# A change to a kernel

A Trainium2 kernel in raw Bass. Each change is traced through the code before it is run; then its result is given, and at the end why.

## The inputs

From the reference program:

~~~python
D_MODEL = 1024
BATCH = 1
SEQ = 256
DEPTH = 1
HEAD_DIM = 64
A_HEADS = 4
B_HEADS = 4
C_HEADS = 8
C_KV_HEADS = 2
A_W = A_HEADS * HEAD_DIM
B_W = B_HEADS * HEAD_DIM
C_QW = C_HEADS * HEAD_DIM
C_KVW = C_KV_HEADS * HEAD_DIM
N_BRANCH = 3
IN_SIZES = (A_W, A_W, A_W, B_W, B_W, B_W, B_HEADS, C_QW, C_KVW, C_KVW, D_MODEL, D_MODEL, D_MODEL)
IN_COLS = sum(IN_SIZES)
MOBA_BLOCK = 256
MOBA_TOPK = 3
Q_BLOCK = 128
WINDOW = 128
NUM_BUCKETS = 32
MAX_DISTANCE = 4096
D_FF = 2816
CONV_WIDTH = 3
EPS = 1e-6
NEG = -1e30
SCALE = HEAD_DIM ** -0.5
MEM_LEN = 256
D_MIX = D_MODEL
D_RWKV = D_MIX // 2
D_CONV = D_MIX - D_RWKV
RWKV_HEAD = 64
RWKV_HEADS = D_RWKV // RWKV_HEAD
CONV_WIDTH_2 = 31
DECAY_LORA = 64
AAA_LORA = 64
MV_LORA = 32
GATE_LORA = 128
XA_HEADS = 4
XA_HEAD_DIM = D_MODEL // XA_HEADS
D_FF_2 = -(-8 * D_MODEL // (3 * 256)) * 256
RMS_EPS = 1e-6
LN_EPS = 1e-5
GN_EPS = 64e-5
DECAY_SCALE = math.exp(-0.5)
N_RWKV_COLS = 3 * D_RWKV + DECAY_LORA + AAA_LORA + GATE_LORA
def setup_inputs(seed=0):
    out = dict(first_inputs(seed))
    for name, value in second_inputs(seed + 1).items():
        if name != "x":
            out[name + "_2"] = value
    return out
def setup_inputs(seed=0):
    import zlib
    import numpy as np
    out = dict(_drawn_inputs(seed))
    spreads = {}
    factors = {'sinks': 3.041, 'conv_b': 2.691, 'conv_ln_b_2': 4.463, 'k_k_2': 7.708, 'lnx_b_2': 5.841}
    for name, (base, spread) in spreads.items():
        noise = np.random.default_rng([zlib.crc32(name.encode()), seed]).standard_normal(out[name].shape)
        drawn = base * np.exp(spread * noise) if base else spread * noise
        out[name] = __import__('jax').numpy.asarray(drawn.astype(out[name].dtype))
    for name, factor in factors.items():
        out[name] = (out[name] * factor).astype(out[name].dtype)
    return out
~~~

## The kernel

This version passes the check below. Parts that the changes do not touch are left out, as marked.

~~~python
import math
from contextlib import ExitStack
import numpy as np
import concourse.bass as bass
from concourse import mybir
F32 = mybir.dt.float32
F32R = mybir.dt.float32r
ALU = mybir.AluOpType
ACT = mybir.ActivationFunctionType
AX = mybir.AxisListType
P = 128
T = 256
TT = T // P
D = 1024
KD = D // P
HD = 64
# ... lines 17 to 24 left out
CHUNK = 64
CHUNKS = T // CHUNK
TAPS = 31
NUM_BUCKETS = 32
BIAS_ROW = 384
RAW = 4
# ... lines 31 to 33 left out
STAGE_SLABS = (("qkv", 9), ("gates", 12), ("proj", 4), ("w_o", 4), ("up", 22), ("down", 11),
# ... lines 35 to 43 left out
FIRST_UNIT, _n = {}, 0
for _name, _count in STAGE_UNITS:
    FIRST_UNIT[_name] = _n
    _n += _count
UNIT_SIGNAL, _others = {}, 0
for _name, _count in STAGE_UNITS:
    for _i in range(_count):
# ... lines 51 to 54 left out
        if _slab is None:
            _others += 1
            UNIT_SIGNAL[FIRST_UNIT[_name] + _i] = ("out_ready", _others)
        else:
            UNIT_SIGNAL[FIRST_UNIT[_name] + _i] = ("slab_used", FIRST_SLAB[_name] + _slab + 1)
VEC_PARTS = (("ln1", 8), ("ln2", 8), ("g0", 8), ("g2", 8), ("g4", 8), ("mem_g", 8), ("mu", 14),
             ("tap", TAPS * 4), ("conv_b", 4), ("ln_g", 4), ("ln_b", 4), ("w0", 4), ("a0", 4),
             ("k_k", 4), ("k_a", 4), ("r_k", 4), ("lnx_g", 4), ("lnx_b", 4))
VEC, _n = {}, 0
for _name, _count in VEC_PARTS:
    VEC[_name] = _n
    _n += _count
VECS = _n
FILL = {"ln1": 0, "merged": 1, "ln2": 2, "g0": 3, "mem": 4, "mixed": 5, "g2": 6, "xa": 7, "g4": 8}
TRANSPOSED = ("ln1", "ln2", "g0", "mem", "g2", "g4")
STATS = {"ln1": 0, "ln2": 1, "ln_f": 2, "g0": 3, "mem": 4, "y1": 5, "g2": 6, "y3": 7, "g4": 8, "y5": 9}
# ... lines 71 to 76 stand in the diff
              ("incl_st", CHUNK), ("ident_st", CHUNK), ("scan", T), ("eps", 1), ("ln_eps", 1), ("gn_eps", 1),
              ("level0_t", CHUNK), *((f"level{i}", CHUNK) for i in range(LEVELS)),
              ("causal", 384), ("cum", 2 * P), ("turn", P))
# ... lines 80 to 84 left out
LATE_PARTS = (("ident32", 32), ("heads", 32), ("center", P), ("spread", 4 * P))
LATE_AT = _n = MASKS["causal"][0]
for _name, _count in LATE_PARTS:
# ... lines 88 to 94 stand in the diff
            *((f"{step}{c}", 4) for c in range(CHUNKS) for step in ("r", "u", "s")),
            ("gc", 10), ("gv", 128))
MEM_DONE, _n = {}, 0
# ... lines 98 to 101 left out
HEAD_GROUPS = (("A", 0), ("B", 4), ("C", 8), ("C", 12))
SEMAPHORES = (
# ... lines 104 to 107 left out
    "dve_step",
    "fb_split", "bias_ps_ready", "bias_row_ready", "z_ready", "e_ready",
    "log1p_ready", "neglog_ready", "cum_ready", "scores_ready", "scores_freed",
# ... lines 111 to 117 stand in the diff
    "feat_ready", "tok_ready", "tok_evac", "prod1_ready", "prod1_evac", "pvec_in", "fb_hi", "bonus_evac", "vb_ready",
    "z_mm", "l_mm", "z_st_ready", "tz_mm", "t_mm", "t_ready", "tt_ready",
    "mv_ready", "mv_evac", "r_mm", "r_evac", "u_mm", "u_evac", "s_mm", "s_ready", "y_mm", "y2_mm", "y2_evac", "ysum_ready",
# ... lines 121 to 126 left out
class Steps:
    def __init__(self, engine, semaphore):
        self.engine, self.semaphore, self.count, self.turn, self.per_turn = engine, semaphore, 0, None, 0
    def do(self, instruction):
        instruction.then_inc(self.semaphore, 1)
        self.count += 1
    def settle(self):
        if self.turn is None:
            self.engine.wait_ge(self.semaphore, self.count)
        else:
            self.engine.wait_ge(self.semaphore, self.turn * self.per_turn + self.count)
def build(nc, x_in, mem_in, weights, fb_w, pairs_vec, vec_in, rows_in, masks_in, late_in, onehot_in, table_in,
          row_small, lora_in, bias_scratch, out):
    with ExitStack() as ctx:
        def sb(name, shape, dt=F32, where=ctx):
            return where.enter_context(nc.sbuf_tensor(name, shape, dt))
        sems = {name: ctx.enter_context(nc.semaphore(name)) for name in SEMAPHORES}
        raw_in = [ctx.enter_context(nc.semaphore(f"raw_in_{s}")) for s in range(RAW)]
        out_freed = [sems["out_freed_0"], sems["out_freed_1"]]
        ps = ctx.enter_context(nc.psum_tensor("ps", [P, 8, 512], F32))
# ... lines 147 to 155 left out
        vec = sb("vec", [P, VECS])
# ... lines 157 to 162 left out
        def m(name):
            at, width = MASKS[name]
            return masks[:, at:at + width]
# ... lines 166 to 190 left out
        rw = sb("rw", [P, 12, 4 * T], F32, rwkv)
        glu = sb("glu", [P, 4, TAPS - 1 + T], F32, rwkv)
        cacc = sb("cacc", [P, 4, T], F32, rwkv)
        tok = sb("tok", [P, 3, TT, 512], F32, rwkv)
# ... lines 195 to 197 left out
        state = sb("state", [P, 2, 4, HD], F32, rwkv)
# ... lines 199 to 207 left out
        def mixed_tiles(i):
            if i == IN2["lora"]:
                return (wa[:, 0, :], 12), (wa[:, 1, :], 13)
            for name, mu in (("k", 4), ("r", 0), ("v", 8)):
                if i in IN2[name]:
                    t = 2 * IN2[name].index(i)
                    return (rt(name, t), mu + t), (rt(name, t + 1), mu + t + 1)
        lora_w = row_gain[:, :].rearrange("p (a n) -> p a n", a=2)
        SLOT = {"k": 0, "beta": 1, "a": 2, "P": 3, "w": 4, "Pinv": 5, "Pprev": 6, "tmp": 7, "r": 8,
                "kk": 9, "v": 10, "g": 11}
        def rwide(name):
            return rw[:, SLOT[name], :]
# ... lines 220 to 223 left out
        ru = rwide("Pprev").rearrange("p (a n) -> p a n", a=2)
        mv = rwide("Pinv").rearrange("p (a n) -> p a n", a=TT)
        LT = rwide("w").rearrange("p (u n) -> p u n", u=16)
        Z_st = glu[:, :, :].rearrange("p a n -> p (a n)")[:, 0:1024].rearrange("p (u n) -> p u n", u=16)
# ... lines 228 to 237 stand in the diff
        def banks(b, count):
            return ps[:, b:b + count, :].rearrange("p a n -> p (a n)")
        ident, ones_head, ones_all = m("ident"), m("ones_head"), m("ones_all")
        block = ctx.enter_context(nc.Block())
        @block.sync
        def _(sp):
# ... lines 244 to 252 left out
            with sp.Fori(0, turns) as turn:
                for s in range(RAW):
                    sp.wait_ge(sems["lo_ready"], turn * RAW + (s + 1))
                    src = weights[bass.ds(turn * RAW + (RAW + s), 1)].rearrange("a p n -> (a p) n")
                    sp.dma_start(raw[:, s, :], src).then_inc(raw_in[s], 16)
# ... lines 258 to 265 left out
        def _(pool):
            pool.dma_start(vec[:, :], vec_in).then_inc(sems["consts_in"], 16)
            for src, dst in ((fb_w, fbw[:, :]), (onehot_in, onehot[:, :, :]), (table_in, table[:, :]),
                             (row_small.partition_broadcast(P), small[:, :])):
                pool.dma_start(dst, src).then_inc(sems["small_in"], 16)
            def load_row_gain(n, free_after):
                if free_after:
# ... lines 273 to 278 stand in the diff
            pool.wait_ge(sems["bias_rows_out"], 32)
            for first, place, width in ((0, P, P), (P, 0, 2 * P)):
                src = bass.AP(bias_scratch.tensor, place, [[1, P], [BIAS_ROW, 12], [1, width]])
                pool.dma_start(bias[:, :, first:first + width], src).then_inc(sems["bias_in"], 16)
            pool.wait_ge(sems["x_ready"], X_READY["w_o"] + TT)
            pool.dma_start(pvec[:, :, :], pairs_vec).then_inc(sems["pvec_in"], 16)
# ... lines 285 to 291 stand in the diff
                    .then_inc(sems["taps_ready"], 1)
            pool.wait_ge(sems["x_ready"], X_READY["ln_f"] + TT)
            pool.dma_start(lora_w[:, :, :], lora_in).then_inc(sems["lora_in"], 16)
# ... lines 295 to 301 stand in the diff
                pool.wait_ge(sems["hi_ready"], n + 1)
                nc.gpsimd.tensor_tensor(w_lo[:, n % SPLIT, :], raw[:, n % RAW, :], w_hi[:, n % SPLIT, :].bitcast(F32),
                                        ALU.subtract).then_inc(sems["lo_ready"], 1)
# ... lines 305 to 307 left out
        def _(act):
            A = nc.scalar.activation
# ... lines 310 to 320 left out
            def sumsq(name, src, waits=None):
# ... lines 322 to 334 left out
            def fill_normed(name):
                z, col = TRANSPOSED.index(name), VEC["mem_g" if name == "mem" else name]
                for k in range(KD):
                    act.wait_ge(sems["xt_ready"], 4 * z + k // 2 + 1)
                    A(hT_hi[:, k, :], ps[:, transposed_bank(name, k), k % 2 * T:k % 2 * T + T], ACT.Copy,
                      scale=vec[:, col + k:col + k + 1]).then_inc(sems["hT_hi_ready"], 1)
            def unit(u, turn=0):
                signal, count = UNIT_SIGNAL[u]
                act.wait_ge(sems[signal], count + 4 * turn)
                return bank(u % 2)
            def evacuated(u, instruction):
                instruction.then_inc(out_freed[u % 2], 1)
            def wait_unit(u):
                act.wait_ge(out_freed[u % 2], u // 2 + 1)
# ... lines 349 to 361 left out
            for i, (dst, s) in enumerate(((0, scale), (2, 1.0), ("v", 0), (4, scale), (6, 1.0), ("v", 256),
                                          (8, scale), (10, scale), ("kv", 512))):
                splits(n0 + i + 1)
                src = unit(u0 + i).rearrange("p (a n) -> p a n", a=2)
# ... lines 366 to 377 left out
            def exps(g):
                act.wait_ge(sems["negmax_ready"], g + 1)
                for i in range(4):
                    for qt in range(TT):
                        s, e = (0, P) if qt == 0 else (P, 3 * P)
                        col = qt * 16 + 4 * g + i
                        A(sc[:, g % 2, i, s:e], sc[:, g % 2, i, s:e], ACT.Exp, bias=ast[:, 88 + col:89 + col],
                          accum_out=ast[:, 120 + col:121 + col]).then_inc(sems["probs_ready"], 1)
# ... lines 386 to 421 left out
            def up_pair(p, turn=0):
                n, u = FIRST_SLAB["up"] + 2 * p, FIRST_UNIT["up"] + 2 * p
                for s in range(2):
                    src = unit(u + s, turn)
                    if s == 0 and p >= 2:
                        act.wait_ge(sems["g_lo_ready"], p - 1 + 2 * turn)
                    for c in range(2):
                        col = 4 * (2 * s + c)
# ... lines 430 to 435 left out
                act.wait_ge(out_freed[u % 2], u // 2 + 1 + 2 * turn)
# ... lines 437 to 449 left out
            def mix_base(u, tiles):
                src = unit(u)
# ... lines 452 to 468 stand in the diff
                for t in range(4):
                    A(rt(name, t), banks(2 + 2 * j, 2)[:, t * T:(t + 1) * T], ACT.Sigmoid,
                      bias=vec[:, VEC[vec_name] + t:VEC[vec_name] + t + 1]).then_inc(sems["logw_ready"], 1)
            n0, u0 = FIRST_SLAB["in2"], FIRST_UNIT["in2"]
            for i in range(11):
                splits(n0 + i + 1)
                if i in IN2["gate"]:
                    half = IN2["gate"].index(i)
                    evacuated(u0 + i, A(rwide("tmp")[:, half * 512:half * 512 + 512], unit(u0 + i), ACT.Sigmoid))
                elif i not in IN2["value"]:
# ... lines 479 to 483 left out
                elif i == 2:
                    act.wait_ge(sems["mem_in"], 32)
                    sumsq("mem", lambda t: xn[:, t, :])
                elif i == 3:
                    lora_sigmoid(0, "w", "w0")
# ... lines 489 to 500 stand in the diff
                    A(rwide("Pprev"), rwide("Pprev"), ACT.Exp, scale=-DECAY_SCALE).then_inc(sems["decay_ready"], 1)
                    act.wait_ge(sems["decay_ready"], 1)
                    A(rwide("P"), rwide("P"), ACT.Exp, scale=-DECAY_SCALE).then_inc(sems["decay_ready"], 1)
# ... lines 504 to 512 stand in the diff
            to_token_rows(1, 1, 6)
            act.wait_ge(sems["cmean_used"], 1)
            A(csq.rearrange("p t n -> p (t n)"), cacc[:, :, :].rearrange("p a n -> p (a n)"), ACT.Square)\
                .then_inc(sems["csq_ready"], 1)
            n_m, u_m, n_o = FIRST_SLAB["mem"], FIRST_UNIT["mem"], FIRST_SLAB["out2"]
# ... lines 518 to 524 left out
            for t in range(4):
                A(rt("g", t), rt("g", t), ACT.Copy, scale=vec[:, VEC["lnx_g"] + t:VEC["lnx_g"] + t + 1])\
                    .then_inc(sems["gain_ready"], 1)
            act.wait_ge(sems["cn_ready"], 1)
            for t in range(4):
                A(cacc[:, t, :], cacc[:, t, :], ACT.Silu, bias=vec[:, VEC["ln_b"] + t:VEC["ln_b"] + t + 1],
                  scale=vec[:, VEC["ln_g"] + t:VEC["ln_g"] + t + 1]).then_inc(sems["csilu_ready"], 1)
            memory_units = [0]
            def memory_until(point):
                while memory_units[0] < MEM_DONE[point]:
                    i = memory_units[0]
                    if i < 4:
                        dst, src = kmT[:, 2 * i:2 * i + 2, :].rearrange("p a n -> p (a n)"), unit(u_m + i)
                    else:
                        dst = vm[:, :, (i - 4) * T:(i - 3) * T]
                        src = unit(u_m + i).rearrange("p (t n) -> p t n", t=TT)
# ... lines 541 to 557 left out
            for half in range(2):
                A(rwide("tmp")[:, half * 512:half * 512 + 512], bank(2 + half), ACT.Square).then_inc(sems["gsq_ready"], 1)
# ... lines 560 to 568 left out
            for t in range(4):
                A(hT_hi[:, t, :], cacc[:, t, :], ACT.Copy).then_inc(sems["hT_hi_ready"], 1)
# ... lines 571 to 582 left out
            def cross_exps(h):
                act.wait_ge(sems["xnegmax"], h + 1)
                for qt in range(TT):
                    col = 2 * h + qt
                    A(xs[:, h, qt, :], ps[:, 2 + h % 2, qt * T:(qt + 1) * T], ACT.Exp, bias=cst[:, 8 + col:9 + col],
                      accum_out=cst[:, 16 + col:17 + col]).then_inc(sems["xprobs"], 1)
# ... lines 589 to 609 left out
            def gu_pair(p, turn=0):
                n, u = FIRST_SLAB["gu2"] + 2 * p, FIRST_UNIT["gu2"] + 2 * p
                split(n + 1, turn)
                src = unit(u, turn)
                if p >= 2:
                    act.wait_ge(sems["g_lo_ready"], PAIRS + p - 1 + 2 * turn)
                A(ub[:, p % 2, 0, :, :].rearrange("p a n -> p (a n)"), src, ACT.Silu).then_inc(out_freed[u % 2], 1)
# ... lines 617 to 619 left out
            def gu_high(p, turn=0):
                u = FIRST_UNIT["gu2"] + 2 * p + 1
                act.wait_ge(out_freed[u % 2], u // 2 + 1 + 2 * turn)
# ... lines 623 to 633 left out
        def _(dve):
            V = nc.vector
            step = Steps(dve, sems["dve_step"])
# ... lines 637 to 645 left out
            def do(instruction):
                step.do(instruction)
            def settle():
                step.settle()
            def unit(u, turn=0):
                signal, count = UNIT_SIGNAL[u]
                dve.wait_ge(sems[signal], count + 4 * turn)
                return bank(u % 2)
            def evacuated(u, instruction):
                instruction.then_inc(out_freed[u % 2], 1)
            def wait_unit(u, turn=0):
                dve.wait_ge(out_freed[u % 2], u // 2 + 1 + 2 * turn)
# ... lines 658 to 668 left out
            def fill_normed(name, tiles=range(KD)):
                z, col = FILL[name], VEC["mem_g" if name == "mem" else name]
# ... lines 671 to 692 left out
            src = unit(u0 + 9)
# ... lines 694 to 701 left out
            V.tensor_scalar(ast[:, 16:24], ast[:, 16:24], 1.0, None, ALU.add).then_inc(sems["z_ready"], 1)
# ... lines 703 to 707 left out
            V.tensor_copy(neglog_wide[:, :, :, :], ast[:, 40:48].rearrange("p (t h) -> p t h", t=TT)
                          .unsqueeze(3).broadcast_to([P, TT, 4, P])).then_inc(sems["neglog_ready"], 1)
# ... lines 710 to 712 left out
            def maxima(g):
                kind, _ = HEAD_GROUPS[g]
                if g >= 2:
                    dve.wait_ge(sems["pT_ready"], 4 * (g - 1))
                for i in range(4):
                    h = 4 * g + i
                    dve.wait_ge(sems["scores_ready"], h + 1)
                    dst = sc[:, g % 2, i, :]
                    if kind == "B":
                        V.scalar_tensor_tensor(out=dst[:, 0:P], in0=ps[:, 2 + h % 2, 0:P], scalar=ast[:, 48 + i:49 + i],
                                               in1=m("causal")[:, 0:P], op0=ALU.add, op1=ALU.add)
                        V.scalar_tensor_tensor(out=dst[:, P:384], in0=ps[:, 2 + h % 2, P:384],
                                               scalar=ast[:, 52 + i:53 + i], in1=m("causal")[:, P:384],
                                               op0=ALU.add, op1=ALU.add).then_inc(sems["scores_freed"], 1)
# ... lines 727 to 777 left out
            wait_unit(FIRST_UNIT["gates"] + 11)
            wait_unit(FIRST_UNIT["gates"] + 10)
            for j in range(12):
                splits(n0 + (j // 4 + 1 if j < 8 else 3 + (j - 8) // 2) )
                branch, q = j // 4, j % 4
                gate = sig[:, 8 * branch + 2 * q:8 * branch + 2 * q + 2, :].rearrange("p a n -> p (a n)")
# ... lines 784 to 800 left out
            def add_acc(name):
                for t in range(TT):
# ... lines 803 to 806 left out
                    V.tensor_tensor(x[:, t, :], x[:, t, :], banks(4 + 2 * t, 2), ALU.add).then_inc(sems["x_ready"], 1)
# ... lines 808 to 816 left out
            def up_pair(p, turn=0):
                n, u = FIRST_SLAB["up"] + 2 * p, FIRST_UNIT["up"] + 2 * p
                for s in range(2):
                    src = unit(u + s, turn)
                    dve.wait_ge(sems["base_ready"], 4 * p + 2 * s + 2 + 8 * turn)
                    for tap in (1, 0):
                        lag = 2 - tap
                        for c in range(2):
                            dst = ub[:, p % 2, s, c, lag:T]
# ... lines 826 to 845 left out
            with dve.Fori(0, (PAIRS - 1) // 2) as turn:
                step.turn = turn
                up_pair(1, turn)
                up_pair(2, turn)
            step.turn = None
            step.count += step.per_turn * ((PAIRS - 1) // 2 - 1)
# ... lines 852 to 857 left out
                V.scalar_tensor_tensor(out=x[:, t, :], in0=x[:, t, :], scalar=inverse_rms("ln_f", t),
                                       in1=row_gain[:, :], op0=ALU.mult, op1=ALU.mult).then_inc(sems["x_ready"], 1)
            do(V.memset(glu[:, :, 0:TAPS - 1], 0.0))
# ... lines 861 to 866 stand in the diff
                if i in IN2["value"]:
                    half = IN2["value"].index(i)
                    src = unit(u0 + i)
                    wait_unit(u0 + i - 1)
                    gate = rwide("tmp")[:, half * 512:half * 512 + 512].rearrange("p (a n) -> p a n", a=2)
                    evacuated(u0 + i, V.tensor_tensor(glu[:, 2 * half:2 * half + 2, TAPS - 1:], gate,
                                                      src.rearrange("p (a n) -> p a n", a=2), ALU.mult))
                elif i not in IN2["gate"]:
                    src = unit(u0 + i)
                    mixed[0] += 2
                    dve.wait_ge(sems["shift_base"], mixed[0])
                    for c, (dst, mu) in enumerate(mixed_tiles(i)):
                        ins = V.scalar_tensor_tensor(out=dst[:, 1:T], in0=src[:, c * T:(c + 1) * T - 1],
                                                     scalar=vec[:, VEC["mu"] + mu:VEC["mu"] + mu + 1], in1=dst[:, 1:T],
# ... lines 881 to 884 left out
                elif i == 4:
# ... lines 886 to 891 left out
                    dve.wait_ge(sems["logw_ready"], 4)
                    for t in range(4):
                        do(V.tensor_tensor_scan(out=rt("P", t), data0=m("scan"), data1=rt("w", t), initial=0.0,
                                                op0=ALU.mult, op1=ALU.add))
                    settle()
                    V.tensor_tensor(rwide("Pprev"), rwide("P"), rwide("w"), ALU.subtract).then_inc(sems["cum2_ready"], 1)
                elif i == 5:
                    dve.wait_ge(sems["logw_ready"], 8)
                    for t in range(4):
                        do(V.tensor_scalar(rt("beta", t), rt("a", t), -1.0, vec[:, VEC["k_a"] + t:VEC["k_a"] + t + 1],
                                           ALU.add, ALU.mult))
# ... lines 903 to 914 left out
                    do(V.tensor_tensor(rwide("beta"), rwide("a"), rwide("Pinv"), ALU.mult))
                    do(V.tensor_copy(pc[:, :, :], r4("P")[:, :, CHUNK - 1:T:CHUNK]))
                elif i == 8:
# ... lines 918 to 920 left out
                    do(V.tensor_tensor(rwide("beta"), rwide("beta"), rwide("kk"), ALU.mult))
                    do(V.tensor_tensor(rwide("kk"), rwide("kk"), rwide("Pprev"), ALU.mult))
                    wait_unit(u0 + 8)
                    settle()
                    for t in range(4):
                        ins = V.scalar_tensor_tensor(out=rt("Pprev", t), in0=rt("r", t),
                                                     scalar=vec[:, VEC["r_k"] + t:VEC["r_k"] + t + 1],
# ... lines 928 to 930 left out
                    settle()
                    do(V.tensor_tensor(rwide("k"), rwide("k"), rwide("Pinv"), ALU.mult))
                    V.tensor_tensor(rwide("r"), rwide("r"), rwide("P"), ALU.mult).then_inc(sems["feat_ready"], 1)
                elif i == 10:
                    dve.wait_ge(sems["cmean_ready"], 1)
# ... lines 936 to 941 stand in the diff
            def masked(i):
                dst, mask = products[i]
                dve.wait_ge(sems["prod1_ready"], i + 1)
                V.tensor_tensor(dst, banks(PAIR_BANK[i], 2).rearrange("p (u n) -> p u n", u=16),
                                m(mask).unsqueeze(1).broadcast_to([P, 16, CHUNK]), ALU.mult)\
                    .then_inc(sems["prod1_evac"], 1)
            masked(0)
            unit_st = m("ident_st").unsqueeze(1).broadcast_to([P, 8, CHUNK])
            for q in range(2):
                us = slice(8 * q, 8 * q + 8)
                dve.wait_ge(sems["prod1_evac"], 1)
                do(V.tensor_tensor(tt_st[:, us, :], LT[:, us, :], m("level0_t").unsqueeze(1).broadcast_to([P, 8, CHUNK]),
                                   ALU.mult))
                settle()
# ... lines 956 to 972 left out
            V.tensor_tensor(rwide("v"), banks(0, 2), rwide("v"), ALU.mult).then_inc(sems["bonus_evac"], 1)
# ... lines 974 to 1001 left out
            for c in range(CHUNKS):
                rows = slice(64 * (c % 2), 64 * (c % 2) + 64)
# ... lines 1004 to 1008 left out
                else:
                    dve.wait_ge(sems["r_mm"], c)
                    V.tensor_tensor(own[1], ps[rows, 2:4, 0:256].rearrange("p e (t n) -> p e t n", t=4), own[0],
                                    ALU.add).then_inc(sems["r_evac"], 1)
# ... lines 1013 to 1015 left out
                V.tensor_scalar(ru[rows, 1, :], ps[rows, 4, :], -1.0, None, ALU.mult).then_inc(sems["u_evac"], 1)
# ... lines 1017 to 1030 left out
            V.tensor_tensor(rwide("w"), rwide("w"), banks(6, 2), ALU.add).then_inc(sems["ysum_ready"], 1)
            dve.wait_ge(sems["gain_ready"], 4)
            for half in range(2):
                span = slice(half * 512, half * 512 + 512)
                dve.wait_ge(sems["gsq_ready"], half + 1)
# ... lines 1036 to 1041 left out
            for half in range(2):
                span = slice(half * 512, half * 512 + 512)
                dve.wait_ge(sems["gb_ready"], half + 1)
# ... lines 1045 to 1056 left out
            def add_normed(name, acc, gain):
                dve.wait_ge(sems["row_gain_in"], 16 * (gain + 1))
                for t in range(TT):
# ... lines 1060 to 1062 left out
                    V.tensor_tensor(x[:, t, :], x[:, t, :], xn[:, t, :], ALU.add).then_inc(sems["x_ready"], 1)
# ... lines 1064 to 1096 left out
            def gu_pair(p, turn=0):
# ... lines 1098 to 1102 left out
                src = unit(u + 1, turn)
# ... lines 1104 to 1115 left out
        def _(pe):
            mm = nc.tensor.matmul
# ... lines 1118 to 1122 left out
            def bank_free(u, turn=0):
                if u >= 2:
                    pe.wait_ge(out_freed[u % 2], u // 2 + 2 * turn)
# ... lines 1126 to 1155 left out
            def token_products(name, left, ready):
                n0, count = FIRST_SLAB[name], dict(STAGE_SLABS)[name]
# ... lines 1158 to 1212 left out
            mm(ps[:, 7, 4:8], tri, ast[:, 44:48], start=False, stop=True).then_inc(sems["cum_ready"], 1)
            def scores(g):
                kind, _ = HEAD_GROUPS[g]
                for i in range(4):
# ... lines 1217 to 1219 left out
                    rows = slice(64 * (i % 2), 64 * (i % 2) + 64)
                    qtile, ktile = {"A": (i // 2, 2 + i // 2), "B": (4 + i // 2, 6 + i // 2),
                                    "C": (8 + 2 * (g - 2) + i // 2, 12)}[kind]
                    dst = bank(2 + h % 2)
# ... lines 1224 to 1244 left out
            def weighted_values(h):
                g, i = divmod(h, 4)
                o, rows = h // 2, slice(64 * (h % 2), 64 * (h % 2) + 64)
                col = {"A": 64 * i, "B": 256 + 64 * i, "C": 512 + 64 * (i % 2)}[HEAD_GROUPS[g][0]]
# ... lines 1249 to 1254 left out
            for u in (u0 + 8, u0 + 9):
                pe.wait_ge(out_freed[u % 2], u // 2 + 1)
# ... lines 1257 to 1271 left out
            for j in range(12):
                s, q = (j // 4, j % 4) if j < 8 else (2 + (j - 8) // 2, (j - 8) % 2)
                hi, lo = slab(n0 + s)
                first, depth, width = ((0, 2, D), (2, 2, D), (4, 4, 512), (4, 4, 512))[s]
# ... lines 1276 to 1296 left out
            def loras():
                pe.wait_ge(sems["lora_in"], 16)
                pe.wait_ge(sems["lora_ready"], 2)
                for i, (rows, j) in enumerate(((slice(0, 64), 0), (slice(64, 128), 0), (slice(0, 128), 1))):
# ... lines 1301 to 1303 left out
                    last.then_inc(sems["lora_out"], 1)
            def head_rows(b, name, signal):
                for t in range(4):
                    last = mm(ps[32 * t:32 * t + 32, b, 0:T], m("heads"), rt(name, t), start=True, stop=True)
                last.then_inc(sems[signal], 1)
            def spread(b, signal):
                for t in range(4):
                    last = mm(banks(b, 2)[:, t * T:(t + 1) * T], m("spread")[:, t * P:(t + 1) * P], rs[:, :],
# ... lines 1312 to 1314 left out
            def to_tokens(b, name):
                for mt in range(TT):
                    for t in range(4):
# ... lines 1318 to 1330 stand in the diff
                                tap = TAPS_PER_GROUP * j + r
# ... lines 1332 to 1345 stand in the diff
            for i in range(11):
# ... lines 1347 to 1369 stand in the diff
            PAIR_BANK = (2, 4, 4, 6)
            def pair_products(i):
                left, right = (("beta", "kk"), ("k", "kk"), ("k", "r"), ("beta", "r"))[i]
                for t in range(4):
                    for mt in range(TT):
                        for e in range(2):
                            for half in range(2):
                                rows, cols = slice(64 * e, 64 * e + 64), slice((2 * mt + half) * CHUNK, (2 * mt + half + 1) * CHUNK)
                                at = (2 * t + mt) * CHUNK
                                last = mm(ps[64 * half:64 * half + 64, PAIR_BANK[i] + e, at:at + CHUNK],
                                          rt(left, t)[rows, cols], rt(right, t)[rows, cols], start=True, stop=True)
# ... lines 1381 to 1408 left out
            memory = memory_groups()
            def fill(point):
# ... lines 1411 to 1419 stand in the diff
            to_tokens(0, "v")
            pe.wait_ge(sems["prod1_evac"], 1)
            for q in range(2):
                blockwise(2 + q, LT, lambda rows, u: m("ident_st")[rows, :], q).then_inc(sems["l_mm"], 1)
            pe.wait_ge(sems["csq_ready"], 1)
            for t in range(4):
                last = mm(ps[:, 4, 0:T], ones_all, csq[:, t, :], start=(t == 0), stop=(t == 3))
            last.then_inc(sems["cvar_ready"], 1)
            pe.wait_ge(sems["tok_evac"], 1)
            to_tokens(6, "beta")
# ... lines 1430 to 1465 left out
            for c in range(CHUNKS):
                mt, rows = c // 2, slice(64 * (c % 2), 64 * (c % 2) + 64)
# ... lines 1468 to 1474 left out
            for c in range(CHUNKS):
                mt, rows = c // 2, slice(64 * (c % 2), 64 * (c % 2) + 64)
# ... lines 1477 to 1507 left out
                for t, e in heads:
                    at, er, u = (2 * t + e) * 64, slice(64 * e, 64 * e + 64), 8 * e + 2 * t + mt
                    dst = banks(6, 2)[er, t * T + c * CHUNK:t * T + (c + 1) * CHUNK]
# ... lines 1511 to 1530 left out
            for u in (u0 + 2, u0 + 3):
                pe.wait_ge(out_freed[u % 2], u // 2 + 1)
# ... lines 1533 to 1603 left out
def kernel(**inputs):
# ... lines 1605 to 1607 left out
    def columns(w):
        return w.reshape(KD, P, -1, 256).transpose(2, 1, 0, 3).reshape(-1, P, SLAB)
    def rows(w):
        return w.reshape(-1, 2, P, D).transpose(0, 2, 1, 3).reshape(-1, P, SLAB)
# ... lines 1612 to 1615 left out
    up, gu = columns(v["w_up"][0]), columns(v["w_gu_2"][0])
    in2 = columns(v["w_in_first_2"])
    wkv = v["wkv_2"][0]
    def interleaved(slabs):
        return slabs.reshape(2, PAIRS, P, SLAB).transpose(1, 0, 2, 3).reshape(2 * PAIRS, P, SLAB)
    weights = np.concatenate([
# ... lines 1622 to 1628 stand in the diff
    gains = v["norm_gains_2"][0]
    vec = np.concatenate([a.reshape(-1, P) for a in (
        v["ln1"], v["ln2"], gains[0], gains[2], gains[4], v["mem_norm_g_2"], v["mu_first_2"], v["conv_w_2"][0],
# ... lines 1632 to 1638 left out
    lora = np.stack([np.concatenate([v["w_up_2"][0], v["a_up_2"][0]]), v["g_up_2"][0]], axis=1)
    fb = w_in[:, 1536:1540].reshape(KD, P, 4).transpose(1, 0, 2).reshape(P, KD * 4)
    masks, late, onehot = shape_constants()
    arrays = {"x": v["x"], "mem": v["mem_2"], "weights": weights, "fb_w": fb, "pairs_vec": pairs_vec, "vec": vec,
# ... lines 1643 to 1653 left out
~~~

## The check

Each version is built for the chip and then run in the instruction-level simulator with its race detector on. The run must end, and the outputs must be finite and agree with the reference within bounds. A version can fail by a data race, a semaphore race, a deadlock, NaN or inf, wrong values, a read of memory that it has not written, or a refusal by the build. The simulator fills memory that was never written with NaN and refuses most reads of bytes that still belong to an earlier tile.

## Change 1, to the kernel above

~~~diff
--- before.py
+++ after.py
@@ -71,6 +71,7 @@
 ACCS = {"w_o": 0, "down": 1, "out2": 2, "wo2": 3, "down2": 4}
 X_READY = {"w_o": 0, "down": 2, "ln_f": 4, "y1": 6, "y3": 8, "y5": 10}
 LEVELS = 6
+PE_TILES = 2
 TAP_GROUPS = 4
 TAPS_PER_GROUP = 8
 MASK_PARTS = (("ident", P), ("ones_head", P), ("ones_all", P), ("strict_st", CHUNK),
@@ -88,7 +89,7 @@
     MASKS[_name] = (_n, _count)
     _n += _count
 LATE_COLS = _n - LATE_AT
-IN2 = {"lora": 0, "gate": (1, 5), "value": (2, 6), "k": (3, 4), "r": (7, 8), "v": (9, 10)}
+IN2 = {"lora": 0, "gate": (5, 1), "value": (6, 2), "k": (3, 4), "r": (7, 8), "v": (9, 10)}
 MEM_GROUPS = 16
 MEM_FILL = (("q2", 5), ("t2", 4), ("z3", 5), ("q3", 5), ("t3", 4), ("z4", 5), ("q4", 5), ("t4", 4),
             ("z5", 5), ("q5", 5), ("mv", 4),
@@ -111,7 +112,7 @@
     "negmax_ready", "probs_ready", "sink_ready", "norm_ready", "pT_ready", "pT_evac", "pv_ready",
     "oT_hi_ready", "oT_lo_ready", "merged_ready",
     "base_ready", "silu_ready", "prod_ready", "g_hi_ready", "g_lo_ready",
-    "late_in", "taps_ready", "shift_base", "conv_mm", "conv_evac", "conv_sum", "cacc_ready", "cmean_ready",
+    "late_in", "taps_ready", "shift_base", "conv_mm", "conv_evac", "conv_sum", "conv_dve", "pool_step", "conv_pool", "cacc_ready", "cmean_ready",
     "cmean_used", "csq_ready", "cvar_ready", "crstd_ready", "cn_ready", "csilu_ready",
     "lora_in", "lora_ready", "lora_out", "logw_ready", "cum2_ready", "decay_ready", "kk_ready",
     "kksq_ready", "kksum_ready", "kkmax_ready", "kkrs_ready", "kkinv_ready", "kkb_ready", "rk_ready", "bonus_ready",
@@ -228,10 +229,11 @@
         T_st = rwide("tmp").rearrange("p (u n) -> p u n", u=16)
         tt_st = rwide("a").rearrange("p (u n) -> p u n", u=16)
         by_k, by_kr, by_br = stk[:, 0, :, :], stk[:, 1, :, :], rwide("P").rearrange("p (u n) -> p u n", u=16)
-        tap_homes = (tok[:, 0, :, :].rearrange("p a n -> p (a n)"), tok[:, 1, :, :].rearrange("p a n -> p (a n)"),
-                     tok[:, 2, :, :].rearrange("p a n -> p (a n)"), rwide("v"))
+        tap_homes = (tok[:, 0, :, :].rearrange("p a n -> p (a n)"), rwide("v"))
         tap_diag = [home[:, 0:TAPS * 32].rearrange("p (k n) -> p k n", k=TAPS) for home in tap_homes]
         partial = stk[:, :, :, :].rearrange("p a u n -> p (a u n)").rearrange("p (i n) -> p i n", i=4)
+        odd_taps = rwide("beta")[:, 0:T]
+        tap_prod, tap_sum = (tok[:, i, :, :].rearrange("p a n -> p (a n)").rearrange("p (k n) -> p k n", k=4) for i in (1, 2))
         csq = tok[:, 2, :, :].rearrange("p a n -> p (a n)").rearrange("p (t n) -> p t n", t=4)
         def bank(b):
             return ps[:, b, :]
@@ -273,6 +275,33 @@
                     pool.wait_ge(sems["x_ready"], free_after)
                 pool.dma_start(row_gain[:, :], rows_in[n].partition_broadcast(P)).then_inc(sems["row_gain_in"], 16)
             load_row_gain(0, 0)
+            def pool_taps():
+                pool.wait_ge(sems["lora_out"], 3)
+                u = FIRST_UNIT["in2"] + IN2["value"][1]
+                pool.wait_ge(out_freed[u % 2], u // 2 + 1)
+                step = Steps(pool, sems["pool_step"])
+                t = 3
+                for tap in range(0, TAPS, 4):
+                    count = min(4, TAPS - tap)
+                    one = glu[:, t, tap:tap + T]
+                    shifted = bass.AP(one.tensor, one.offset, [one.ap[0], [1, count], [1, T]])
+                    col = VEC["tap"] + 4 * tap + t
+                    taps = vec[:, col:col + 4 * count - 3:4].unsqueeze(2).broadcast_to([P, count, T])
+                    dst = tap_prod if tap else tap_sum
+                    if tap:
+                        step.settle()
+                    step.do(nc.gpsimd.tensor_tensor(dst[:, 0:count, :], shifted, taps, ALU.mult))
+                    if tap:
+                        step.settle()
+                        step.do(nc.gpsimd.tensor_tensor(tap_sum[:, 0:count, :], tap_sum[:, 0:count, :], tap_prod[:, 0:count, :],
+                                                        ALU.add))
+                step.settle()
+                step.do(nc.gpsimd.tensor_tensor(tap_prod[:, 0:2, :], tap_sum[:, 0:2, :], tap_sum[:, 2:4, :], ALU.add))
+                step.settle()
+                step.do(nc.gpsimd.tensor_tensor(tap_sum[:, 0, :], tap_prod[:, 0, :], tap_prod[:, 1, :], ALU.add))
+                step.settle()
+                nc.gpsimd.tensor_scalar(cacc[:, t, :], tap_sum[:, 0, :], vec[:, VEC["conv_b"] + t:VEC["conv_b"] + t + 1], None,
+                                        ALU.add).then_inc(sems["conv_pool"], 1)
             pool.wait_ge(sems["bias_row_ready"], 2)
             pool.dma_start(bias_scratch[0:4, :], bias_row[0:4, 0, :]).then_inc(sems["bias_rows_out"], 16)
             pool.dma_start(bias_scratch[4:12, :], bias_row[0:8, 1, :]).then_inc(sems["bias_rows_out"], 16)
@@ -285,7 +314,7 @@
             pool.dma_start(masks[:, LATE_AT:LATE_AT + LATE_COLS], late_in).then_inc(sems["late_in"], 16)
             pool.wait_ge(sems["late_in"], 16)
             pool.wait_ge(sems["x_ready"], X_READY["down"] + TT)
-            for t in range(4):
+            for t in range(PE_TILES):
                 taps = vec[:, VEC["tap"] + t:VEC["tap"] + 4 * TAPS:4]
                 nc.gpsimd.tensor_tensor(tap_diag[t], m("ident32").unsqueeze(1).broadcast_to([P, TAPS, 32]),
                                         taps.unsqueeze(2).broadcast_to([P, TAPS, 32]), ALU.mult)\
@@ -295,7 +324,7 @@
             pool.wait_ge(sems["xt_ready"], 4 * (TRANSPOSED.index("g0") + 1))
             for t in range(TT):
                 pool.dma_start(xn[:, t, :], mem_in[0, t * P:(t + 1) * P, :]).then_inc(sems["mem_in"], 16)
-            pool.wait_ge(sems["lora_out"], 3)
+            pool_taps()
             load_row_gain(1, 0)
             pool.wait_ge(sems["lo_ready"], FIRST_SLAB["mem"])
             for n in range(FIRST_SLAB["mem"], FIRST_SLAB["out2"]):
@@ -452,17 +481,14 @@
                 for c, (dst, mu) in enumerate(tiles):
                     A(dst, src[:, c * T:(c + 1) * T], ACT.Copy, scale=omu[:, mu:mu + 1])\
                         .then_inc(sems["shift_base"], 1)
-            def conv_out(half):
-                act.wait_ge(sems["conv_mm"], half + 1)
-                if half == 1:
-                    act.wait_ge(sems["conv_sum"], 1)
+            def conv_out():
+                act.wait_ge(sems["conv_mm"], 1)
                 for i in range(4):
                     A(partial[:, i, :], bank(4 + i), ACT.Copy).then_inc(sems["conv_evac"], 1)
-            def conv_total(half):
-                act.wait_ge(sems["conv_sum"], half + 1)
-                for j in range(2):
-                    t = 2 * half + j
-                    A(cacc[:, t, :], ps[:, 2 + 2 * half, j * T:(j + 1) * T], ACT.Identity,
+            def conv_total():
+                act.wait_ge(sems["conv_sum"], 1)
+                for t in range(PE_TILES):
+                    A(cacc[:, t, :], ps[:, 4, t * T:(t + 1) * T], ACT.Identity,
                       bias=vec[:, VEC["conv_b"] + t:VEC["conv_b"] + t + 1]).then_inc(sems["cacc_ready"], 1)
             def lora_sigmoid(j, name, vec_name):
                 act.wait_ge(sems["lora_out"], j + 1)
@@ -489,12 +515,9 @@
                     lora_sigmoid(1, "a", "a0")
                     act.wait_ge(sems["lora_out"], 3)
                     A(rwide("g"), banks(6, 2), ACT.Copy).then_inc(sems["logw_ready"], 1)
-                elif i == 4:
-                    conv_out(0)
                 elif i == 5:
                     act.wait_ge(sems["kk_ready"], 1)
                     A(rwide("r"), rwide("kk"), ACT.Square).then_inc(sems["kksq_ready"], 1)
-                    conv_total(0)
                 elif i == 6:
                     act.wait_ge(sems["cum2_ready"], 1)
                     A(rwide("Pinv"), rwide("P"), ACT.Exp, scale=DECAY_SCALE).then_inc(sems["decay_ready"], 1)
@@ -504,9 +527,9 @@
                     act.wait_ge(sems["kkmax_ready"], 1)
                     A(rs[:, :], rs[:, :], ACT.Sqrt).then_inc(sems["kkrs_ready"], 1)
                 elif i == 7:
-                    conv_out(1)
+                    conv_out()
                 elif i == 8:
-                    conv_total(1)
+                    conv_total()
             def to_token_rows(n, i, b):
                 act.wait_ge(sems["tok_ready"], n)
                 A(tok[:, i, :, :].rearrange("p a n -> p (a n)"), banks(b, 2), ACT.Copy).then_inc(sems["tok_evac"], 1)
@@ -861,6 +884,30 @@
             normed("g0")
             fill_normed("g0")
             n0, u0 = FIRST_SLAB["in2"], FIRST_UNIT["in2"]
+            tap_pairs = [0]
+            def conv_taps(pairs):
+                t = 2
+                for _ in range(pairs):
+                    first = 2 * tap_pairs[0]
+                    tap_pairs[0] += 1
+                    if first:
+                        settle()
+                    for tap in (first, first + 1):
+                        if tap == TAPS:
+                            settle()
+                            V.tensor_tensor(cacc[:, t, :], cacc[:, t, :], odd_taps, ALU.add).then_inc(sems["conv_dve"], 1)
+                            break
+                        dst = odd_taps if tap % 2 else cacc[:, t, :]
+                        src, col = glu[:, t, tap:tap + T], VEC["tap"] + 4 * tap + t
+                        if tap == 0:
+                            do(V.tensor_scalar(dst, src, vec[:, col:col + 1], vec[:, VEC["conv_b"] + t:VEC["conv_b"] + t + 1],
+                                               ALU.mult, ALU.add))
+                        elif tap == 1:
+                            do(V.tensor_scalar(dst, src, vec[:, col:col + 1], None, ALU.mult))
+                        else:
+                            do(V.scalar_tensor_tensor(out=dst, in0=src, scalar=vec[:, col:col + 1], in1=dst, op0=ALU.mult,
+                                                      op1=ALU.add))
+            TAP_PLAN = {2: 2, 3: 2, 4: 1, 5: 3, 6: 4, 7: 3, 8: 1}
             mixed = [0]
             for i in range(11):
                 splits(min(n0 + i + 1, FIRST_SLAB["mem"] - 1))
@@ -936,6 +983,10 @@
                     src = ps[:, 5, 0:T].unsqueeze(1).broadcast_to([P, 4, T])
                     V.scalar_tensor_tensor(out=cacc[:, :, :], in0=src, scalar=-1.0 / 512, in1=cacc[:, :, :], op0=ALU.mult,
                                            op1=ALU.add).then_inc(sems["cmean_used"], 1)
+                if i == IN2["value"][1]:
+                    wait_unit(u0 + i)
+                if i in TAP_PLAN:
+                    conv_taps(TAP_PLAN[i])
             next_slab[0] = FIRST_SLAB["out2"]
             products = ((LT, "strict_st"), (by_k, "strict_st"), (by_kr, "incl_st"), (by_br, "incl_st"))
             PAIR_BANK = (2, 4, 4, 6)
@@ -1318,13 +1369,11 @@
                         last = nc.tensor.transpose(ps[:, b + mt, t * P:(t + 1) * P], rt(name, t)[:, mt * P:(mt + 1) * P],
                                                    ident)
                 last.then_inc(sems["tok_ready"], 1)
-            def convolve(half):
-                pe.wait_ge(sems["taps_ready"], 2 * half + 2)
-                u = FIRST_UNIT["in2"] + IN2["value"][half]
+            def convolve():
+                pe.wait_ge(sems["taps_ready"], PE_TILES)
+                u = FIRST_UNIT["in2"] + IN2["value"][0]
                 pe.wait_ge(out_freed[u % 2], u // 2 + 1)
-                if half == 1:
-                    pe.wait_ge(sems["conv_evac"], 4)
-                for t in (2 * half, 2 * half + 1):
+                for t in range(PE_TILES):
                     for r in range(TAPS_PER_GROUP):
                         for i in range(4):
                             for j in range(TAP_GROUPS):
@@ -1332,14 +1381,14 @@
                                 if tap == TAPS:
                                     continue
                                 rows = slice(32 * i, 32 * i + 32)
-                                last = mm(ps[32 * j:32 * j + 32, 4 + i, t % 2 * T:t % 2 * T + T], tap_diag[t][rows, tap, :],
+                                last = mm(ps[32 * j:32 * j + 32, 4 + i, t * T:t * T + T], tap_diag[t][rows, tap, :],
                                           glu[rows, t, tap:tap + T], start=(r == 0),
                                           stop=(r == TAPS_PER_GROUP - 1 or tap == TAPS - 1))
                 last.then_inc(sems["conv_mm"], 1)
-            def conv_totals(half):
-                pe.wait_ge(sems["conv_evac"], 4 * half + 4)
+            def conv_totals():
+                pe.wait_ge(sems["conv_evac"], 4)
                 for i in range(4):
-                    last = mm(ps[32 * i:32 * i + 32, 2 + 2 * half, :], m("ident32"), partial[:, i, :], start=True, stop=True)
+                    last = mm(ps[32 * i:32 * i + 32, 4, :], m("ident32"), partial[:, i, :], start=True, stop=True)
                 last.then_inc(sems["conv_sum"], 1)
             n0, u0 = FIRST_SLAB["in2"], FIRST_UNIT["in2"]
             pe.wait_ge(sems["late_in"], 16)
@@ -1347,23 +1396,20 @@
                 used(features(n0 + i, u0 + i, FILL["g0"] if i == 0 else None))
                 if i == 2:
                     loras()
-                elif i == 4:
-                    pe.wait_ge(sems["logw_ready"], 9)
-                    convolve(0)
-                elif i == 5:
-                    conv_totals(0)
                 elif i == 6:
                     pe.wait_ge(sems["kksq_ready"], 1)
                     head_rows(3, "r", "kksum_ready")
                 elif i == 7:
-                    convolve(1)
+                    pe.wait_ge(sems["logw_ready"], 9)
+                    convolve()
                 elif i == 8:
                     pe.wait_ge(sems["kkinv_ready"], 1)
-                    pe.wait_ge(sems["cacc_ready"], 2)
                     spread(2, "kkb_ready")
-                    conv_totals(1)
+                    conv_totals()
                 elif i == 9:
-                    pe.wait_ge(sems["cacc_ready"], 4)
+                    pe.wait_ge(sems["cacc_ready"], PE_TILES)
+                    pe.wait_ge(sems["conv_dve"], 1)
+                    pe.wait_ge(sems["conv_pool"], 1)
                     for t in range(4):
                         last = mm(ps[:, 5, 0:T], ones_all, cacc[:, t, :], start=(t == 0), stop=(t == 3))
                     last.then_inc(sems["cmean_ready"], 1)
@@ -1411,9 +1457,8 @@
                 for _ in range(dict(MEM_FILL)[point]):
                     next(memory, None)
             pe.wait_ge(sems["feat_ready"], 1)
-            pe.wait_ge(sems["cacc_ready"], 2)
             pair_products(0)
-            pe.wait_ge(sems["conv_evac"], 8)
+            pe.wait_ge(sems["conv_evac"], 4)
             to_tokens(6, "k")
             for u in (u0 + 9, u0 + 10):
                 pe.wait_ge(out_freed[u % 2], u // 2 + 1)
@@ -1622,7 +1667,7 @@
         columns(w_in[:, 0:1536]), columns(qc), columns(w_in[:, 2052:2308]), columns(w_in[:, 2308:]),
         rows(v["w_pa"][0]), rows(v["w_pb"][0]), w_pc.transpose(2, 1, 0, 3).reshape(2, P, SLAB), rows(v["w_o"][0]),
         interleaved(up), rows(v["w_down"][0]),
-        in2[[10, 2, 0, 6, 7, 3, 1, 4, 5, 8, 9]], columns(wkv), rows(v["w_out_2"][0]), columns(v["wq_2"][0]), rows(v["wo_2"][0]),
+        in2[[10, 3, 1, 6, 7, 2, 0, 4, 5, 8, 9]], columns(wkv), rows(v["w_out_2"][0]), columns(v["wq_2"][0]), rows(v["wo_2"][0]),
         interleaved(gu), rows(v["w_down_2"][0])])
     taps = np.concatenate([v["conv_w"][0], v["conv_b"]], axis=0)
     pairs_vec = taps.reshape(4, 2, PAIRS, 2, P).transpose(4, 2, 1, 3, 0).reshape(P, PAIRS, 16)
~~~

### Trace

1. Hunks in order.
 - `PE_TILES = 2` is new.
 - `IN2` gate becomes (5, 1) and value (6, 2).
 - Semaphores `conv_dve`, `pool_step`, `conv_pool` are added.
 - `tap_homes` shrinks to tok[0] and `rwide("v")`. New views: `odd_taps` = `rwide("beta")[:, 0:T]`, `tap_prod` = tok[1], `tap_sum` = tok[2].
 - Pool gets `pool_taps` (channel tile 3) and builds two `tap_diag` tiles.
 - ACT has one `conv_out` (i=7) and one `conv_total` (i=8), reading bank 4.
 - DVE gets `conv_taps` (channel tile 2), called after iterations 2 to 8 by `TAP_PLAN`, plus `wait_unit(u0 + i)` at i=2.
 - PE has one `convolve` at i=7 (banks 4 to 7), one `conv_totals` at i=8 (bank 4), and new waits at i=9. Two later waits change.
 - The `in2` slab order changes.

2. Slab order against `IN2`. Old unit 1 took slab 2 and unit 2 took slab 0 (half 0); old units 5 and 6 took 3 and 1 (half 1). Now unit 1 takes slab 3, unit 2 slab 1, unit 5 slab 2, unit 6 slab 0. `IN2["gate"].index(1)` = 1 and `IN2["value"].index(2)` = 1, so glu tiles 2 and 3 come from units 1 and 2, tiles 0 and 1 from units 5 and 6. This agrees.

3. PE convolution. It waits `taps_ready` 2, which the two Pool builds give, then the value unit at i=6. Tile 0 writes columns 0:256 and tile 1 columns 256:512 of banks 4 to 7. Can the `start` of tile 1 spoil tile 0? The Trainium skill's PSUM page says a first matmul clears bits of the bank and quadrant, not data. Tile 0's groups are finished by then, and tile 1's later groups r > 0 add onto columns already set by its own r=0. The four row tiles i use different banks. Closed. The lora data in these banks is protected by `pe.wait_ge(sems["logw_ready"], 9)`, moved ahead of `convolve()`.

4. Totals. ACT waits `conv_mm` 1 and copies four banks to `partial`; PE waits `conv_evac` 4 and writes bank 4; ACT reads `ps[:, 4, t * T:(t + 1) * T]` after `conv_sum` 1. `cacc_ready` reaches 2 and PE waits for 2 at i=9, before bank 5 and before `pair_products` uses bank 4. The dropped `cacc_ready` waits guarded reads of bank 2, which no longer holds totals.

5. Pool taps. The first trip, tap 0, multiplies four shifts into `tap_sum`. Each later trip settles, multiplies into `tap_prod`, settles and adds. The last trip is tap 28 with count 3: the furthest glu column is 28 + 2 + 255 = 285, and a row has 30 + 256 = 286 columns, so it stays inside. Tap columns: `col:col + 4*3 - 3:4` gives three. After it, slots 0+2 and 1+3 are added, then the pair, then the bias. All operands are SBUF. Start: `out_freed` of unit i=2 covers tiles 2 and 3. End: `conv_pool` is waited by PE at i=9.
 Can ACT overwrite tok[1] or tok[2] early? tok[1] is filled after `tok_ready` 1, which PE gives after i=9. `csq` (tok[2]) follows `cmean_used`, which follows `cmean_ready`. Both close on `pe.wait_ge(sems["conv_pool"], 1)`.

6. Deadlock question. PE at i=9 waits `conv_dve`, given by DVE after iteration 8. DVE iteration 8 needs unit 8 and `kkb_ready`; PE issues both before that wait. Pool needs only `lora_out` 3 and unit 2. No cycle in the printed lines.

7. DVE tap counts. Pairs: 2+2+1+3+4+3+1 = 16, taps 0 to 31. Pair 15 does tap 30 into `cacc`, then at tap 31 settles, adds `odd_taps` and increments `conv_dve` in iteration 8. Taps 1, 3, ..., 29 accumulate in `odd_taps`. Each pair begins with `settle()`. Within a pair of two taps the two destinations differ. The arithmetic is right if both accumulators stay untouched from iteration 2 to iteration 8.

8. Do they stay untouched? `cacc[:, 2, :]` meets no other printed writer in that span: `conv_total` writes tiles 0 and 1, Pool tile 3. `odd_taps` is `rwide("beta")[:, 0:T]`, which is `rw[:, 1, 0:256]`. After iteration 4 five pairs are done, so it holds taps 1, 3, 5, 7, 9.
 Iteration 5 then runs `do(V.tensor_scalar(rt("beta", t), rt("a", t), -1.0, ... ALU.add, ALU.mult))` for t = 0 to 3. The definition of `rt` is left out, but `rt("P", t)` for four t fills what `rwide("P")` then reads, so the four tiles are the whole slot in any order. Thus `odd_taps` is overwritten with (a - 1) * k_a.

9. Does anything save or restore the sum? `conv_taps(3)` at the end of iteration 5 settles and runs tap 11 as `in1=dst`, onto the overwritten contents. The partial sum of taps 1 to 9 is gone. Later, before the branch `elif i == 8`, `do(V.tensor_tensor(rwide("beta"), rwide("a"), rwide("Pinv"), ALU.mult))` overwrites it again. At tap 31 the remainder enters `cacc[:, 2, :]`, hence the layer norm over all channels (`cmean` sums four tiles) and the output.

10. The damage runs the other way too. Iteration 7 ends with `conv_taps(3)`, which adds taps 25, 27 and 29 into `beta[:, 0:T]`. Iteration 8 computes `rwide("beta") * rwide("kk")` from it. The a * Pinv value was written at iteration 7 or earlier, so tile 0 of beta carries convolution products. Iteration 8's own last pair only reads `odd_taps`, after beta has been multiplied by kk, so `cacc` tile 2 also receives a beta * kk term.

11. Is this a race before it is a wrong value? The writers are all on DVE. At the edge from iteration 4 to 5, tap 9 writes `odd_taps` and the next printed write of `rt("beta", 0)` follows `wait_ge(sems["logw_ready"], 8)` with no printed settle. Both are writes on one strict FIFO engine. The skill's warning about a missing wait measures a read after a write, and says nothing about the order of two such writes. At iteration 8 the read of beta after tap 29 is a read after a write; whether a settle stands between them depends on lines 918 to 920, left out. A race report is therefore possible, not shown.

12. Weighing. Slab order, PSUM, Pool and semaphore counts close. The certain fault on every schedule is the shared `beta` slot: the odd-tap accumulator lives from iteration 2 to 8 while iteration 5 and a later one rewrite it, and beta in turn absorbs taps. The values are initialised, so the forecast is finite but wrong output, with a same-engine race report on `beta` as the lesser possibility.

Verdict before the run: it gives wrong values (chance of passing: 4 in 100).

### Result

The version failed with a data race.

~~~text
RaceCondition: Single-core race (core 0)
WRITE(rw) without proper synchronization with prior op WRITE(rw) which is DVE instruction #374, but this WRITE is only synchronized with DVE instructions through #371.
Prior Instruction I-1906 : DVE TensorScalarPtr out=[dt.float32@rw_set+1024:[[12288, 128], [1, 256]]] in=[dt.float32@glu_set+581:[[1144, 128], [1, 256]], dt.float32@vec_set+100:[[226, 128], [1, 1]], dt.float32@rw_set+1024:[[12288, 128], [1, 256]]] op0=AluOpType.mult reverse0=False op1=AluOpType.add reverse1=False apply_transpose=False is_tensor_scalar_addr=False is_scalar_tensor_tensor=True is_tensor_tensor_scan=False negate_second_output=False  update:S[dve_step]++1
Current Instruction I-1910 : DVE TensorScalarPtr wait:S[logw_ready]>=8 out=[dt.float32@rw_set+1024:[[12288, 128], [1, 256]]] in=[dt.float32@rw_set+2048:[[12288, 128], [1, 256]], -1, dt.float32@vec_set+210:[[226, 128], [1, 1]]] op0=AluOpType.add reverse0=False op1=AluOpType.mult reverse1=False apply_transpose=False is_tensor_scalar_addr=False is_scalar_tensor_tensor=False is_tensor_tensor_scan=False negate_second_output=False  update:S[dve_step]++1
~~~

## Trying a fix

Steps 8 and 11 already found this fault: DVE #374, the tap 9 update of `odd_taps` at `rw_set+1024`, meets iteration 5's write of `rt("beta", 0)`, synchronized only through #371. A settle would still lose the sum, so the accumulator needs storage untouched through iteration 8. `cacc[:, 3, :]` serves, if Pool's final write waits for `conv_dve`.

~~~diff
--- before.py
+++ after.py
@@ -233,5 +233,5 @@
         tap_diag = [home[:, 0:TAPS * 32].rearrange("p (k n) -> p k n", k=TAPS) for home in tap_homes]
         partial = stk[:, :, :, :].rearrange("p a u n -> p (a u n)").rearrange("p (i n) -> p i n", i=4)
-        odd_taps = rwide("beta")[:, 0:T]
+        odd_taps = cacc[:, 3, :]
         tap_prod, tap_sum = (tok[:, i, :, :].rearrange("p a n -> p (a n)").rearrange("p (k n) -> p k n", k=4) for i in (1, 2))
         csq = tok[:, 2, :, :].rearrange("p a n -> p (a n)").rearrange("p (t n) -> p t n", t=4)
@@ -301,4 +301,5 @@
                 step.do(nc.gpsimd.tensor_tensor(tap_sum[:, 0, :], tap_prod[:, 0, :], tap_prod[:, 1, :], ALU.add))
                 step.settle()
+                pool.wait_ge(sems["conv_dve"], 1)
                 nc.gpsimd.tensor_scalar(cacc[:, t, :], tap_sum[:, 0, :], vec[:, VEC["conv_b"] + t:VEC["conv_b"] + t + 1], None,
                                         ALU.add).then_inc(sems["conv_pool"], 1)
~~~

The odd taps no longer share bytes with beta, and Pool writes tile 3 only after DVE's final add has read it. Nothing printed that DVE needs before `conv_dve` waits for Pool's work behind the new wait (PE waits for `conv_pool` only at i=9), so no printed cycle arises; no memory is added. Remaining risks are a left-out early use of `cacc` tile 3, a left-out Pool dependency before DVE iteration 8, and a second race that the first report hid. Chance of passing: 80 in 100.

The patched version passed the check.

The run confirms the move of `odd_taps` together with the Pool wait; neither edit was tested alone, and the patched version was not run on a chip. It cures the fault, since beta and the odd-tap sum no longer share bytes. The new wait is needed because the odd-tap sum now borrows the tile into which Pool writes its result. It gives up the overlap of Pool's final bias add with DVE's last taps.

## Why change 1 failed

The rule comes from the message: a later write of the same bytes on DVE must be ordered after the earlier one by a wait or an explicit drain, not merely by program order. Before the change no convolution sum lived in a slot of `rw`; the partial sums were in PSUM and `partial`, so beta had only its own writers. A chip would be harmed in either write order, because the two values cannot both survive in the same bytes (not run).

The trace in hindsight. Steps 8 to 10 reached the cause, and their tap counts hold on a recount. Step 11 went wrong. It found the exact pair of the message, with "no printed settle" between them, then discounted it because "Both are writes on one strict FIFO engine". That assumed queue order satisfies the race detector for two writes.

The printed code pointed the other way. `Steps` lets an engine wait for its own completions, and on the path from tap 9 to the beta write the only printed wait is the one on `logw_ready`; the body of `splits`, called between them, is left out, and the message shows that nothing there covered tap 9. Step 12 then ranked wrong values first, although the detector stops at the second write, in iteration 5, before an output is compared. The overwrite and the race have one root, so the forecast should have been a data race.

Step 7 has a small slip: "Each pair begins with `settle()`" does not hold for the first pair, because `if first:` skips it there; nothing in the failure rests on that. The patched version has neither the overwrite of step 8 nor the reverse damage of step 10.

To carry over. When a running sum is moved into a slot that other steps rewrite, list every writer of the slot over the sum's life. Under this race detector, two writes of the same bytes on one DVE queue are a data race unless a semaphore wait or an explicit drain orders the second after the first has completed. A wait that merely stands between them, as the one on `logw_ready` does here, is not enough, and the race is reported before the outputs are compared.
